# Two-layer, two-sequence transformer trunk with four gated attention branches

A Trainium2 kernel in Tile, and a series of changes to it. Each change is traced through the code, then its result is given.

The kernel runs `layer` for two layers and two sequences, each held as eight [128, 512] feature blocks, and passes layer 0's result to layer 1 through DRAM tiles in `saved`. Most matmul operands are split into a rounded F32R half and a remainder half, so that a few TensorE products accumulated in PSUM banks stand in for an fp32 product. Each layer normalises its input, projects it, runs dilated, latent, dense and windowed attention, merges the gated branches, and adds the residual. ScalarE does copies, exponentials and tanh, VectorE the elementwise work, and GPSIMD the remainder halves of weights, the folded sums and the cross-partition reductions. All SBUF and PSUM buffers are tagged pool tiles with a fixed number of slots per tag, and the semaphores are generated from tracked reads and writes of those tiles.

## The inputs

The reference program's inputs, by name, type and shape:

~~~text
x_prompt: float32 [1, 512, 1024]
x_sample: float32 [1, 512, 1024]
norm_in: float32 [2, 1024]
w_in: float32 [2, 1024, 8096]
a_q_norm: float32 [2, 256]
w_q_up: float32 [2, 256, 384]
a_kv_norm: float32 [2, 128]
w_kv_up: float32 [2, 128, 512]
b_q_norm: float32 [2, 64]
b_k_norm: float32 [2, 64]
c_sink: float32 [2, 4]
w_branch: float32 [2, 4, 256, 1024]
w_out: float32 [2, 1024, 1024]
final_norm: float32 [1024]
~~~

## The kernel

This version passes the check below.

~~~python
import numpy as np
import concourse.bass as bass
import concourse.tile as tile
from concourse import bass_isa, mybir
from concourse._compat import with_exitstack
F32 = mybir.dt.float32
F32R = mybir.dt.float32r
AF = mybir.ActivationFunctionType
ALU = mybir.AluOpType
RED = bass_isa.ReduceOp
P = 128
T = 512
DM = 1024
NK = DM // P
DEPTH = 2
EPS = 1e-6
NEG = -1e30
SC_A = 96.0**-0.5
SC = 64.0**-0.5
T_D, T_A, T_B, T_C, T_Z, N_T = 0, 12, 15, 19, 23, 31
@with_exitstack
def trunk(ctx, tc, x0, x1, wp, wr, wu, wm, wo, vec, rope, msk, eye, y0, y1):
    nc = tc.nc
    sb = ctx.enter_context(tc.tile_pool(name="sb", bufs=1))
    pp = ctx.enter_context(tc.tile_pool(name="pp", bufs=1, space=bass.MemoryType.PSUM))
    dr = ctx.enter_context(tc.tile_pool(name="dr", bufs=1, space=bass.MemoryType.DRAM))
    mm, act = nc.tensor.matmul, nc.scalar.activation
    tt, stt = nc.vector.tensor_tensor, nc.vector.scalar_tensor_tensor
    ptt = nc.gpsimd.tensor_tensor
    uid = [0]
    def new(tag, shape, dt=F32, bufs=1):
        uid[0] += 1
        return sb.tile(shape, dt, tag=tag, name=f"{tag}_{uid[0]}", bufs=bufs)
    def bank(tag, bufs):
        uid[0] += 1
        return pp.tile([P, T], F32, tag=tag, name=f"{tag}_{uid[0]}", bufs=bufs)
    def pmm():
        return bank("mm", 3)
    def pss():
        return bank("ss", 2)
    def pso():
        return bank("so", 2)
    def pmi():
        return bank("mi", 1)
    def f(ap):
        return ap.bitcast(F32)
    ident = new("ident", [P, P])
    nc.sync.dma_start(out=ident, in_=eye)
    vecs = new("vecs", [P, vec.shape[1]])
    nc.sync.dma_start(out=vecs, in_=vec)
    def vcol(l, j):
        c = l * 24 + j
        return vecs[:, c : c + 1]
    ones = vecs[:, 56:57]
    heads = vecs[:, 57:59]
    phalf = vecs[:, 59:60]
    tabs = {}
    def load_tabs():
        for n, name in enumerate(("cos", "sin", "bcos", "bsin", "atab")):
            tabs[name] = new(name, [P, T])
            nc.sync.dma_start(out=tabs[name], in_=rope[n])
        tabs["band"] = new("band", [P, 384])
        nc.sync.dma_start(out=tabs["band"], in_=msk[:, 0:384])
        tabs["tri"] = new("tri", [P, 384])
        nc.sync.dma_start(out=tabs["tri"], in_=msk[:, 384:768])
        tabs["blk"] = new("blk", [P, P])
        nc.sync.dma_start(out=tabs["blk"], in_=msk[:, 768:896])
    def piece(src, n):
        raw = new("wr", [P, 640], F32, 3)
        nc.sync.dma_start(out=raw[:, :n], in_=src)
        hi = new("wh", [P, 640], F32R, 4)
        nc.scalar.copy(out=hi[:, :n], in_=raw[:, :n])
        lo = new("wl", [P, 640], F32R, 4)
        ptt(out=lo[:, :n], in0=raw[:, :n], in1=f(hi[:, :n]), op=ALU.subtract)
        return hi, lo
    def mm3(ps, wh, wl, xh, xl, first, last):
        mm(ps, wh, xh, start=first, stop=False)
        mm(ps, wh, xl, start=False, stop=False)
        mm(ps, wl, xh, start=False, stop=last)
    def project(ps, src, xn, extra=None):
        for h in range(2):
            wh, wl = piece(src[h], src[h].shape[-1])
            for k in range(4):
                s = slice(k * P, (k + 1) * P)
                x = xn[4 * h + k]
                mm3(ps, wh[:, s], wl[:, s], x[:, 0, :], x[:, 1, :], h + k == 0, h * k == 3)
            if extra is not None:
                pb, yy = extra
                s = slice(4 * P, 5 * P)
                mm3(pb, wh[:, s], wl[:, s], yy[h][:, 0, :], yy[h][:, 1, :], h == 0, h == 1)
    def split(hi, lo, src):
        nc.scalar.copy(out=hi, in_=src)
        tt(out=lo, in0=src, in1=f(hi), op=ALU.subtract)
    def rstd_rows(st, n, dim):
        ms = new("ms", [P, 8], F32, 2)
        nc.vector.tensor_scalar(out=ms[:, :n], in0=st, scalar1=1.0 / dim, scalar2=EPS, op0=ALU.mult, op1=ALU.add)
        rs = new("rstd", [P, 8], F32, 2)
        ptt(out=rs[:, :n], in0=ms[:, :n], in1=phalf.to_broadcast([P, n]), op=ALU.pow)
        return rs
    def across(rs):
        ps = pmi()
        for j in range(4):
            nc.tensor.transpose(ps[:, j * P : (j + 1) * P], rs[:, j : j + 1].to_broadcast([P, P]), ident)
        return ps
    def row_sums(tiles, moving, n):
        st = pmi()
        for j in range(4):
            for i, sq in enumerate(tiles):
                mm(st[:, j * n : (j + 1) * n], sq[:, j * P : (j + 1) * P], moving, start=i == 0, stop=i == len(tiles) - 1)
        return st[:, : 4 * n]
    def norm_rows(xk):
        acc = new("rx", [P, T], F32, 3)
        for k in range(NK):
            if k == 0:
                nc.scalar.square(out=acc, in_=xk[k])
                continue
            sq = new("rs", [P, T], F32, 3)
            nc.scalar.square(out=sq, in_=xk[k])
            tt(out=acc, in0=acc, in1=sq, op=ALU.add)
        return rstd_rows(row_sums([acc], ones, 1), 4, DM)
    def rotary(ps, rows, cos, sin, g=None, gs=None):
        a, b = rows
        x = new("rx", [P, T], F32, 3)
        xs = new("rs", [P, T], F32, 3)
        if g is None:
            tt(out=x[a:b], in0=ps[a:b], in1=cos[a:b], op=ALU.mult)
        else:
            stt(out=x[a:b], in0=ps[a:b], scalar=g[a:b], in1=cos[a:b], op0=ALU.mult, op1=ALU.mult)
        for c in range(a, b, 32):
            o = c ^ 32
            nc.scalar.copy(out=xs[c : c + 32], in_=ps[o : o + 32])
        if gs is None:
            tt(out=xs[a:b], in0=xs[a:b], in1=sin[a:b], op=ALU.mult)
        else:
            stt(out=xs[a:b], in0=xs[a:b], scalar=gs[a:b], in1=sin[a:b], op0=ALU.mult, op1=ALU.mult)
        tt(out=x[a:b], in0=x[a:b], in1=xs[a:b], op=ALU.add)
        return x
    def perm(ap, dil):
        if dil == 1:
            return ap
        return ap.rearrange("p (c i) -> p i c", c=dil)
    def nat(ap, dil):
        if dil == 1:
            return ap
        return ap.rearrange("p (i c) -> p i c", c=dil)
    def nat_c(ap, dil):
        return ap.rearrange("p (i c) -> p c i", c=dil)
    def pack_q(x, dil=1):
        q = new("qk", [P, 2, T], F32R, 8)
        for h in range(2):
            a = 64 * h
            o = 64 - a
            nc.scalar.copy(out=perm(q[a : a + 64, h, :], dil), in_=nat(x[a : a + 64], dil))
            tt(out=perm(q[o : o + 64, h, :], dil), in0=nat(x[a : a + 64], dil), in1=f(perm(q[a : a + 64, h, :], dil)), op=ALU.subtract)
        return q
    def pack_k(x, a, dil=1):
        k = new("qk", [P, 2, T], F32R, 8)
        own = 0 if a == 0 else 1
        src = nat(x[a : a + 64], dil)
        hi = perm(k[a : a + 64, own, :], dil)
        nc.scalar.copy(out=hi, in_=src)
        o = 64 - a
        nc.scalar.copy(out=perm(k[o : o + 64, 1 - own, :], dil), in_=src)
        tt(out=perm(k[o : o + 64, own, :], dil), in0=src, in1=f(hi), op=ALU.subtract)
        tt(out=perm(k[a : a + 64, 1 - own, :], dil), in0=src, in1=f(hi), op=ALU.subtract)
        return k
    def pack_v(ps):
        v = new("v", [P, 4, P], F32R, 5)
        split(v[:, :, 0:64], v[:, :, 64:128], ps)
        return v
    def flip(src, rows):
        ps = pmi()
        a, b = rows
        n = b - a
        for j in range(4):
            nc.tensor.transpose(ps[:, j * n : (j + 1) * n], src[a:b, j * P : (j + 1) * P], ident[a:b, a:b])
        return ps[:, : 4 * n].rearrange("p (j d) -> p j d", j=4)
    def head_norm(ps, x):
        sq = new("rs", [P, T], F32, 3)
        nc.scalar.square(out=sq, in_=ps)
        rs = rstd_rows(row_sums([sq], heads, 2), 8, 64)
        ex = new("rs", [P, T], F32, 3)
        nc.vector.tensor_copy(
            out=ex.rearrange("p (g d) -> p g d", d=64),
            in_=rs.rearrange("p (g o) -> p g o", o=1).to_broadcast([P, 8, 64]),
        )
        rp = pmi()
        for j in range(4):
            nc.tensor.transpose(rp[:, j * P : (j + 1) * P], ex[:, j * P : (j + 1) * P], ident)
        tt(out=x, in0=x, in1=rp, op=ALU.mult)
    def halves(w):
        n = w.shape[-1]
        hi = new("ph", [P, T], F32R, 6)
        lo = new("ph", [P, T], F32R, 6)
        split(hi[:, :n], lo[:, :n], w)
        return hi[:, :n], lo[:, :n]
    def top(t):
        m = new("mr", [P, T], F32, 4)
        nc.gpsimd.partition_all_reduce(m, t, P, RED.max)
        return m
    def total(t):
        s = new("mr", [P, T], F32, 4)
        nc.gpsimd.partition_all_reduce(s, t, P, RED.add)
        return s
    def finish(y, rows, o, acc=None):
        a, b = rows
        u = new("u", [P, T], F32, 2)
        if acc is None:
            nc.scalar.copy(out=u[a:b], in_=o[64:128])
            tt(out=y[a:b], in0=o[0:64], in1=u[a:b], op=ALU.add)
    def gate(y, r0, r1, z, l):
        nc.scalar.copy(out=r0[64:128], in_=r1[64:128])
        nc.vector.reciprocal(out=r0, in_=r0)
        stt(out=r0, in0=z, scalar=0.5, in1=r0, op0=ALU.mult, op1=ALU.mult)
        tt(out=y, in0=y, in1=r0, op=ALU.mult)
        out = new("y", [P, 2, T], F32R, 3)
        split(out[:, 0, :], out[:, 1, :], y)
        return out
    def silu(ps):
        t = new("th", [P, T], F32, 2)
        act(out=t, in_=ps, func=AF.Tanh, scale=0.5)
        z = new("z", [P, T], F32, 2)
        stt(out=z, in0=t, scalar=1.0, in1=ps, op0=ALU.add, op1=ALU.mult)
        return z
    def soft(s, m, pieces):
        for a, b, ma, mb in pieces:
            tt(out=s[:, a:b], in0=s[:, a:b], in1=m[:, ma:mb], op=ALU.subtract)
    def dense_head(scores, v, scale):
        s = new("s", [P, 4 * T], F32, 2)
        for j in range(4):
            ps = pss()
            scores(ps, j)
            act(out=s[:, j * T : (j + 1) * T], in_=ps, func=AF.Copy, scale=scale)
        t = new("mr", [P, T], F32, 4)
        tt(out=t, in0=s[:, 0:T], in1=s[:, T : 2 * T], op=ALU.max)
        for j in (2, 3):
            tt(out=t, in0=t, in1=s[:, j * T : (j + 1) * T], op=ALU.max)
        m = top(t)
        for c in range(2):
            w = s[:, c * 2 * T : (c + 1) * 2 * T]
            w3 = w.rearrange("p (j q) -> p j q", j=2)
            tt(out=w3, in0=w3, in1=m.rearrange("p (o q) -> p o q", o=1).to_broadcast([P, 2, T]), op=ALU.subtract)
            act(out=w, in_=w, func=AF.Exp)
        t = new("mr", [P, T], F32, 4)
        ptt(out=t, in0=s[:, 0:T], in1=s[:, T : 2 * T], op=ALU.add)
        for j in (2, 3):
            ptt(out=t, in0=t, in1=s[:, j * T : (j + 1) * T], op=ALU.add)
        o = pso()
        for j in range(4):
            w = s[:, j * T : (j + 1) * T]
            ph, pl = halves(w)
            mm(o, v[:, j, :], ph, start=j == 0, stop=False)
            mm(o, v[:, j, :], pl, start=False, stop=j == 3)
        return o, total(t)
    def pair_scores(ps, k, ks, q):
        mm(ps, k[:, 0, ks], q, start=True, stop=False)
        mm(ps, k[:, 1, ks], q, start=False, stop=True)
    def dense_pair(q, k, v, z, l):
        y = new("yf", [P, T], F32, 1)
        rr = []
        for h in range(2):
            def scores(ps, j, h=h):
                pair_scores(ps, k, slice(j * P, (j + 1) * P), q[:, h, :])
            o, rs = dense_head(scores, v, SC)
            finish(y, (64 * h, 64 * h + 64), o)
            rr.append(rs)
        return gate(y, rr[0], rr[1], z, l)
    C_OFF = (0, 256, 640, 1024, 1280)
    C_Q = ((0, 256), (0, 384), (128, 512), (256, 512))
    C_M = ((128, 384), (0, 384), (0, 384), (0, 256))
    def window_pair(q, k, v, z, l, sink):
        ss = [new("s", [P, 4 * T], F32, 2) for _ in range(2)]
        for j in range(4):
            a, b = C_Q[j]
            ks = slice(j * P, (j + 1) * P)
            ma, mb = C_M[j]
            if b - a == 256:
                ps = pss()
                pair_scores(ps.rearrange("p (h q) -> p h q", h=2), k, ks, q[:, :, a:b])
                got = [ps[:, 0:256], ps[:, 256:512]]
            else:
                got = []
                for h in range(2):
                    ps = pss()
                    pair_scores(ps[:, : b - a], k, ks, q[:, h, a:b])
                    got.append(ps[:, : b - a])
            for h in range(2):
                stt(out=ss[h][:, C_OFF[j] : C_OFF[j + 1]], in0=got[h], scalar=SC, in1=tabs["tri"][:, ma:mb], op0=ALU.mult, op1=ALU.add)
        y = new("yf", [P, T], F32, 1)
        rr = []
        for h in range(2):
            s = ss[h]
            def fold(eng, op):
                t = new("mr", [P, T], F32, 4)
                eng(out=t[:, 0:256], in0=s[:, 0:256], in1=s[:, 256:512], op=op)
                eng(out=t[:, 256:512], in0=s[:, 1024:1280], in1=s[:, 768:1024], op=op)
                eng(out=t[:, 256:384], in0=t[:, 256:384], in1=s[:, 512:640], op=op)
                eng(out=t[:, 128:256], in0=t[:, 128:256], in1=s[:, 640:768], op=op)
                return t
            m = top(fold(tt, ALU.max))
            nc.vector.tensor_scalar(out=m, in0=m, scalar1=sink[h], scalar2=None, op0=ALU.max)
            for j in range(4):
                a, b = C_Q[j]
                w = s[:, C_OFF[j] : C_OFF[j + 1]]
                tt(out=w, in0=w, in1=m[:, a:b], op=ALU.subtract)
            for c in (0, 640):
                act(out=s[:, c : c + 640], in_=s[:, c : c + 640], func=AF.Exp)
            act(out=m, in_=m, func=AF.Exp, scale=-1.0, bias=sink[h])
            t = fold(ptt, ALU.add)
            o = pso()
            for n, j in enumerate((1, 2, 0, 3)):
                a, b = C_Q[j]
                w = s[:, C_OFF[j] : C_OFF[j + 1]]
                ph, pl = halves(w)
                mm(o[:, a:b], v[:, j, :], ph, start=n == 0, stop=False, skip_group_check=True)
                mm(o[:, a:b], v[:, j, :], pl, start=False, stop=n == 3, skip_group_check=True)
            finish(y, (64 * h, 64 * h + 64), o)
            rs = total(t)
            tt(out=rs, in0=rs, in1=m, op=ALU.add)
            rr.append(rs)
        return gate(y, rr[0], rr[1], z, l)
    D_Q = ((0, 256), (256, 512), (64, 320), (192, 448))
    D_K = (0, 3, 1, 2)
    def dilated_pair(qs, ks_, vs, z, l):
        ss = [new("s", [P, 4 * T], F32, 2) for _ in range(2)]
        band, blk = tabs["band"], tabs["blk"]
        moff = (128, 0, 64, 64)
        for n in range(4):
            a, b = D_Q[n]
            j = D_K[n]
            ps = pss()
            pair_scores(ps.rearrange("p (h q) -> p h q", h=2), ks_[0], slice(j * P, (j + 1) * P), qs[0][:, :, a:b])
            for h in range(2):
                stt(out=ss[h][:, n * 256 : n * 256 + 256], in0=ps[:, h * 256 : h * 256 + 256], scalar=SC, in1=band[:, moff[n] : moff[n] + 256], op0=ALU.mult, op1=ALU.add)
        for gi in (1, 2):
            mask = (band[:, 128:256] if gi == 1 else blk).rearrange("p (o q) -> p o q", o=1).to_broadcast([P, 2, P])
            for half in range(2):
                ps = pss()
                for c in range(2):
                    sl = slice((half * 2 + c) * P, (half * 2 + c + 1) * P)
                    pair_scores(ps[:, c * 256 : c * 256 + 256].rearrange("p (h q) -> p h q", h=2), ks_[gi], sl, qs[gi][:, :, sl])
                p4 = ps.rearrange("p (c h q) -> p c h q", c=2, h=2)
                base = 512 + gi * 512 + half * 256
                for h in range(2):
                    stt(out=ss[h][:, base : base + 256].rearrange("p (c q) -> p c q", c=2), in0=p4[:, :, h, :], scalar=SC, in1=mask, op0=ALU.mult, op1=ALU.add)
        rr, tots = [], []
        for h in range(2):
            s = ss[h]
            s4, s16 = s[:, 1024:1536], s[:, 1536:2048]
            def fold(eng, op):
                t = new("mr", [P, T], F32, 4)
                eng(out=nat(t, 4), in0=nat(s[:, 0:512], 4), in1=perm(s4, 4), op=op)
                eng(out=nat(t, 16), in0=nat(t, 16), in1=perm(s16, 16), op=op)
                eng(out=t[:, 64:320], in0=t[:, 64:320], in1=s[:, 512:768], op=op)
                eng(out=t[:, 192:448], in0=t[:, 192:448], in1=s[:, 768:1024], op=op)
                return t
            m = top(fold(tt, ALU.max))
            tt(out=s[:, 0:512], in0=s[:, 0:512], in1=m, op=ALU.subtract)
            tt(out=s[:, 512:768], in0=s[:, 512:768], in1=m[:, 64:320], op=ALU.subtract)
            tt(out=s[:, 768:1024], in0=s[:, 768:1024], in1=m[:, 192:448], op=ALU.subtract)
            act(out=s[:, 0:1024], in_=s[:, 0:1024], func=AF.Exp)
            for gi, dil in ((1, 4), (2, 16)):
                w = s[:, 512 + gi * 512 : 1024 + gi * 512]
                w3 = w.rearrange("p (c i) -> p c i", c=dil)
                tt(out=w3, in0=w3, in1=nat_c(m, dil), op=ALU.subtract)
            act(out=s[:, 1024:2048], in_=s[:, 1024:2048], func=AF.Exp)
            tots.append(fold(ptt, ALU.add))
        acc = []
        for h in range(2):
            s = ss[h]
            o = pso()
            for n, jj in enumerate((0, 1, 2, 3)):
                a, b = D_Q[jj]
                if jj % 2 == 0:
                    ph, pl = halves(s[:, jj * 256 : jj * 256 + 512])
                pc = (jj % 2) * 256
                mm(o[:, a:b], vs[0][:, D_K[jj], :], ph[:, pc : pc + 256], start=n == 0, stop=False, skip_group_check=True)
                mm(o[:, a:b], vs[0][:, D_K[jj], :], pl[:, pc : pc + 256], start=False, stop=n == 3, skip_group_check=True)
            ac = new("u", [P, T], F32, 2)
            nc.scalar.copy(out=ac, in_=o)
            acc.append(ac)
        for gi, dil in ((1, 4), (2, 16)):
            for half in range(2):
                base = 512 + gi * 512 + half * 256
                ph = new("ph", [P, T], F32R, 6)
                pl = new("ph", [P, T], F32R, 6)
                ph4 = ph.rearrange("p (c h q) -> p c h q", c=2, h=2)
                pl4 = pl.rearrange("p (c h q) -> p c h q", c=2, h=2)
                for h in range(2):
                    w = ss[h][:, base : base + 256].rearrange("p (c q) -> p c q", c=2)
                    nc.scalar.copy(out=ph4[:, :, h, :], in_=w)
                    tt(out=pl4[:, :, h, :], in0=w, in1=f(ph4[:, :, h, :]), op=ALU.subtract)
                o = pso()
                for c in range(2):
                    sl = slice(c * 256, c * 256 + 256)
                    mm(o[:, sl], vs[gi][:, half * 2 + c, :], ph[:, sl], start=True, stop=False)
                    mm(o[:, sl], vs[gi][:, half * 2 + c, :], pl[:, sl], start=False, stop=True)
                for h in range(2):
                    if gi == 1:
                        ov = o.rearrange("p (c h q) -> p c h q", c=2, h=2)[:, :, h, :]
                        av = nat_c(acc[h], 4)[:, half * 2 : half * 2 + 2, :]
                        tt(out=av, in0=ov, in1=av, op=ALU.add)
                    else:
                        for c in range(2):
                            ov = o[:, c * 256 + h * 128 : c * 256 + h * 128 + 128].rearrange("p (c i) -> p c i", c=4)
                            b0 = (half * 2 + c) * 4
                            av = nat_c(acc[h], 16)[:, b0 : b0 + 4, :]
                            tt(out=av, in0=ov, in1=av, op=ALU.add)
        y = new("yf", [P, T], F32, 1)
        for h in range(2):
            d = 64 * h
            nc.scalar.copy(out=y[d : d + 64], in_=acc[h][64:128] if h == 0 else acc[h][0:64])
            tt(out=y[d : d + 64], in0=y[d : d + 64], in1=acc[h][d : d + 64], op=ALU.add)
            rr.append(total(tots[h]))
        return gate(y, rr[0], rr[1], z, l)
    saved = [None, None]
    def layer(l, q_, xin, last_out):
        xt = []
        if l == 0:
            xv = [xin[:, h * 4 : h * 4 + 4, :] for h in range(2)]
        else:
            xv = [saved[q_][:, h * 4 : h * 4 + 4, :] for h in range(2)]
        for h in range(2):
            xl = new("s", [P, 4 * T], F32, 2)
            nc.sync.dma_start(out=xl.rearrange("p (k t) -> p k t", k=4), in_=xv[h])
            xt += [xl[:, k * T : (k + 1) * T] for k in range(4)]
        rs = norm_rows(xt)
        bc = across(rs)
        xn = []
        for k in range(NK):
            t = xt[k]
            stt(out=t, in0=t, scalar=vcol(l, k), in1=bc, op0=ALU.mult, op1=ALU.mult)
            x = new(f"xn{k}", [P, 2, T], F32R)
            split(x[:, 0, :], x[:, 1, :], t)
            xn.append(x)
        if not tabs:
            load_tabs()
        cos, sin, bcos, bsin, atab = (tabs[n] for n in ("cos", "sin", "bcos", "bsin", "atab"))
        def ptile(n):
            ps = pmm()
            project(ps, wp[l, n], xn)
            return ps
        def zpair(i, g):
            return silu(ptile(T_Z + 2 * i + g))
        merged = [None] * NK
        ys = {}
        def proj_d(g):
            qs = []
            qs.append(pack_q(rotary(ptile(T_D + 6 * g), (0, P), cos, sin), 1))
            x = rotary(ptile(T_D + 6 * g + 1), (0, P), cos, sin)
            k1 = pack_k(x, 0, 1)
            k4 = pack_k(x, 64, 4)
            ps = ptile(T_D + 6 * g + 2)
            vt = new("rs", [P, T], F32, 3)
            nc.scalar.copy(out=vt[64:128], in_=ps[64:128])
            x = rotary(ps, (0, 64), cos, sin)
            k16 = pack_k(x, 0, 16)
            v1 = pack_v(flip(vt, (64, 128)))
            qs.append(pack_q(rotary(ptile(T_D + 6 * g + 3), (0, P), cos, sin), 4))
            qs.append(pack_q(rotary(ptile(T_D + 6 * g + 4), (0, P), cos, sin), 16))
            ps = ptile(T_D + 6 * g + 5)
            vt = new("rs", [P, T], F32, 3)
            nc.scalar.copy(out=perm(vt[0:64], 4), in_=nat(ps[0:64], 4))
            nc.scalar.copy(out=perm(vt[64:128], 16), in_=nat(ps[64:128], 16))
            vp = flip(vt, (0, P))
            v4 = pack_v(vp[:, :, 0:64])
            v16 = pack_v(vp[:, :, 64:128])
            return qs, [k1, k4, k16], [v1, v4, v16]
        def proj_pairs(base, ct, st, norms=None):
            out_q = []
            for g in range(2):
                ps = ptile(base + g)
                if norms is None:
                    x = rotary(ps, (0, P), ct, st)
                else:
                    x = rotary(ps, (0, P), ct, st, norms[0], norms[1])
                    head_norm(ps, x)
                out_q.append(pack_q(x))
            ps = ptile(base + 2)
            if norms is None:
                x = rotary(ps, (0, P), ct, st)
            else:
                x = rotary(ps, (0, P), ct, st, norms[2], norms[3])
                head_norm(ps, x)
            ks = [pack_k(x, 0), pack_k(x, 64)]
            ps = ptile(base + 3)
            vt = new("rs", [P, T], F32, 3)
            nc.scalar.copy(out=vt, in_=ps)
            vp = flip(vt, (0, P))
            vs = [pack_v(vp[:, :, 64 * g : 64 * g + 64]) for g in range(2)]
            return out_q, ks, vs
        def latents():
            lat = []
            xq = []
            sqs = []
            for j in range(2):
                ps = ptile(T_A + j)
                x = new("rx", [P, T], F32, 3)
                nc.scalar.copy(out=x, in_=ps)
                sq = new("rs", [P, T], F32, 3)
                nc.scalar.square(out=sq, in_=ps)
                xq.append(x)
                sqs.append(sq)
            bc = across(rstd_rows(row_sums(sqs, ones, 1), 4, 256))
            for j in range(2):
                stt(out=xq[j], in0=xq[j], scalar=vcol(l, 8 + j), in1=bc, op0=ALU.mult, op1=ALU.mult)
                t = new("qk", [P, 2, T], F32R, 8)
                split(t[:, 0, :], t[:, 1, :], xq[j])
                lat.append(t)
            ps = ptile(T_A + 2)
            x = new("rx", [P, T], F32, 3)
            nc.scalar.copy(out=x, in_=ps)
            sq = new("rs", [P, T], F32, 3)
            nc.scalar.square(out=sq, in_=ps)
            bc = across(rstd_rows(row_sums([sq], ones, 1), 4, 128))
            stt(out=x, in0=x, scalar=vcol(l, 10), in1=bc, op0=ALU.mult, op1=ALU.mult)
            t = new("qk", [P, 2, T], F32R, 8)
            split(t[:, 0, :], t[:, 1, :], x)
            lat.append(t)
            ps = pmm()
            wh, wl = piece(wr[l], 512)
            for k in range(NK):
                s = slice(k * 64, (k + 1) * 64)
                mm3(ps[0:64], wh[:, s], wl[:, s], xn[k][:, 0, :], xn[k][:, 1, :], k == 0, k == NK - 1)
            x = new("rx", [P, T], F32, 3)
            xs = new("rs", [P, T], F32, 3)
            tt(out=x[64:96], in0=ps[0:32], in1=atab[0:32], op=ALU.mult)
            tt(out=xs[64:96], in0=ps[32:64], in1=atab[32:64], op=ALU.mult)
            tt(out=x[64:96], in0=x[64:96], in1=xs[64:96], op=ALU.add)
            kr = new("qk", [P, 2, T], F32R, 8)
            split(kr[64:96, 0, :], kr[64:96, 1, :], x[64:96])
            return lat, kr
        def up(h, lat, kr):
            wh, wl = piece(wu[l, h], 384)
            ps = pmm()
            for k in range(2):
                s = slice(k * P, (k + 1) * P)
                mm3(ps, wh[:, s], wl[:, s], lat[k][:, 0, :], lat[k][:, 1, :], k == 0, k == 1)
            x = new("rx", [P, T], F32, 3)
            xs = new("rs", [P, T], F32, 3)
            nc.scalar.copy(out=x[0:64], in_=ps[0:64])
            tt(out=x[64:96], in0=ps[64:96], in1=atab[64:96], op=ALU.mult)
            tt(out=xs[64:96], in0=ps[96:128], in1=atab[96:128], op=ALU.mult)
            tt(out=x[64:96], in0=x[64:96], in1=xs[64:96], op=ALU.add)
            q = new("qk", [P, 2, T], F32R, 8)
            split(q[0:96, 0, :], q[0:96, 1, :], x[0:96])
            ps = pmm()
            mm3(ps, wh[:, 256:384], wl[:, 256:384], lat[2][:, 0, :], lat[2][:, 1, :], True, True)
            k = new("qk", [P, 2, T], F32R, 8)
            split(k[0:64, 0, :], k[0:64, 1, :], ps[0:64])
            nc.scalar.copy(out=k[64:96, :, :], in_=f(kr[64:96, :, :]))
            vt = new("rs", [P, T], F32, 3)
            nc.scalar.copy(out=vt[0:64], in_=ps[64:128])
            v = pack_v(flip(vt, (0, 64)))
            return q, k, v
        def latent_pair(g, lat, kr, z):
            y = new("yf", [P, T], F32, 1)
            rr = []
            for h in range(2):
                q, k, v = up(2 * g + h, lat, kr)
                def scores(ps, j, q=q, k=k):
                    s = slice(j * P, (j + 1) * P)
                    mm3(ps, k[0:96, 0, s], k[0:96, 1, s], q[0:96, 0, :], q[0:96, 1, :], True, True)
                o, rs = dense_head(scores, v, SC_A)
                finish(y, (64 * h, 64 * h + 64), o)
                rr.append(rs)
            return gate(y, rr[0], rr[1], z, l)
        def merge(i, yy):
            for m in range(NK):
                ps, pb = pmm(), pmm()
                project(ps, wm[l, i, m], xn, (pb, yy))
                th = new("th", [P, T], F32, 2)
                act(out=th, in_=ps, func=AF.Tanh, scale=0.5)
                if merged[m] is None:
                    merged[m] = new(f"mg{m}", [P, T], F32)
                    stt(out=merged[m], in0=th, scalar=1.0, in1=pb, op0=ALU.add, op1=ALU.mult)
                else:
                    stt(out=th, in0=th, scalar=1.0, in1=pb, op0=ALU.add, op1=ALU.mult)
                    tt(out=merged[m], in0=merged[m], in1=th, op=ALU.add)
        d0 = proj_d(0)
        z0 = zpair(3, 0)
        yd0 = dilated_pair(*d0, z0, l)
        d1 = proj_d(1)
        z1 = zpair(3, 1)
        yd1 = dilated_pair(*d1, z1, l)
        lat, kr = latents()
        ya = []
        za = [zpair(0, 0)]
        ya.append(latent_pair(0, lat, kr, za[0]))
        merge(3, [yd0, yd1])
        ya.append(latent_pair(1, lat, kr, zpair(0, 1)))
        qb, kb, vb = proj_pairs(T_B, bcos, bsin, [vcol(l, j) for j in (11, 12, 13, 14)])
        yb = [dense_pair(qb[g], kb[g], vb[g], zpair(1, g), l) for g in range(2)]
        merge(0, ya)
        qc, kc, vc = proj_pairs(T_C, cos, sin)
        yc = [window_pair(qc[g], kc[g], vc[g], zpair(2, g), l, [vcol(l, 16 + 2 * g), vcol(l, 17 + 2 * g)]) for g in range(2)]
        merge(1, yb)
        merge(2, yc)
        ms = []
        for m in range(NK):
            t = new("qk", [P, 2, T], F32R, 8)
            act(out=t[:, 0, :], in_=merged[m], func=AF.Copy, scale=0.5)
            stt(out=t[:, 1, :], in0=merged[m], scalar=0.5, in1=f(t[:, 0, :]), op0=ALU.mult, op1=ALU.subtract)
            ms.append(t)
        res = []
        if l < DEPTH - 1:
            saved[q_] = dr.tile([P, NK, T], F32, tag=f"x{q_}", name=f"x{q_}")
        for m in range(NK):
            old = new("u", [P, T], F32, 2)
            nc.sync.dma_start(out=old, in_=xin[:, m, :] if l == 0 else saved_in[q_][:, m, :])
            ps = pmm()
            project(ps, wo[l, m], ms)
            x = new(f"mg{m}", [P, T], F32)
            tt(out=x, in0=ps, in1=old, op=ALU.add)
            res.append(x)
            if l < DEPTH - 1:
                nc.sync.dma_start(out=saved[q_][:, m, :], in_=x)
        if l == DEPTH - 1:
            bc = across(norm_rows(res))
            for k in range(NK):
                stt(out=res[k], in0=res[k], scalar=vecs[:, 48 + k : 49 + k], in1=bc, op0=ALU.mult, op1=ALU.mult)
                nc.sync.dma_start(out=last_out[:, k, :], in_=res[k])
    saved_in = saved
    for l in range(DEPTH):
        for q_, (xin, yout) in enumerate(((x0, y0), (x1, y1))):
            layer(l, q_, xin, yout)
def _constants():
    f32 = np.float32
    pos = np.arange(T, dtype=f32)
    def tab(p, half):
        fr = np.power(f32(10000.0), (-np.arange(half, dtype=f32) * f32(2.0) / f32(2 * half)).astype(f32)).astype(f32)
        ang = (fr[:, None] * p[None, :]).astype(f32)
        return np.cos(ang.astype(np.float64)).astype(f32), np.sin(ang.astype(np.float64)).astype(f32)
    c, s = tab(pos, 32)
    cos = np.concatenate([c, c, c, c])
    sin = np.concatenate([-s, s, -s, s])
    rows, cols = (pos // 64).astype(f32), (pos % 64).astype(f32)
    cr, sr = tab(rows, 16)
    cc, sc = tab(cols, 16)
    bc, bs = np.concatenate([cr, cc]), np.concatenate([sr, sc])
    bcos = np.concatenate([bc, bc, bc, bc])
    bsin = np.concatenate([-bs, bs, -bs, bs])
    ca, sa = tab(pos, 16)
    a = np.concatenate([ca, ca, -sa, sa])
    atab = np.concatenate([a, a])
    rope = np.ascontiguousarray(np.stack([cos, sin, bcos, bsin, atab]))
    k = np.arange(P)[:, None]
    u = np.arange(384)[None, :]
    band = np.where(np.abs(u - 128 - k) <= 64, 0.0, NEG).astype(f32)
    d = np.arange(384)[None, :] - 128 - k
    tri = np.where(np.abs(d) <= 128, 0.0, NEG).astype(f32)
    blk = np.where(k // 32 == np.arange(P)[None, :] // 32, 0.0, NEG).astype(f32)
    return rope, np.ascontiguousarray(np.concatenate([band, tri, blk], axis=1)), np.eye(P, dtype=f32)
def _columns():
    a0, b0, c0, d0, z0, g0 = 0, 416, 928, 1440, 2976, 4000
    run = np.arange
    tiles = []
    for g in range(2):
        base = [d0 + 512 * i for i in range(3)]
        q = [b + 128 * g + run(128) for b in base]
        k = [b + 256 + 64 * g + run(64) for b in base]
        v = [b + 384 + 64 * g + run(64) for b in base]
        tiles += [q[0], np.concatenate([k[0], k[1]]), np.concatenate([k[2], v[0]]), q[1], q[2], np.concatenate([v[1], v[2]])]
    tiles += [a0 + 128 * i + run(128) for i in range(3)]
    ax = _axial()
    axp = np.concatenate([ax, 64 + ax])
    tiles += [b0 + axp, b0 + 128 + axp, b0 + 256 + axp, b0 + 384 + run(128)]
    tiles += [c0 + 128 * i + run(128) for i in range(4)]
    tiles += [z0 + 128 * i + run(128) for i in range(8)]
    kr = a0 + 384 + run(32)
    krs = np.concatenate([kr, kr[16:], kr[:16]])
    return np.concatenate(tiles), krs, g0
def _axial():
    h = np.arange(16)
    return np.concatenate([h, 32 + h, 16 + h, 48 + h])
def _tiles(w, n):
    kk = w.shape[0] // P // 2
    return w.reshape(2, kk, P, n, P).transpose(3, 0, 2, 1, 4).reshape(n, 2, P, kk * P)
def kernel(x_prompt, x_sample, norm_in, w_in, a_q_norm, w_q_up, a_kv_norm, w_kv_up,
           b_q_norm, b_k_norm, c_sink, w_branch, w_out, final_norm):
    import concourse.bacc as _bacc
    import concourse.tile as _tile
    from concourse.bass_utils import run_bass_kernel_spmd as _run
    con = np.ascontiguousarray
    (x_prompt, x_sample, norm_in, w_in, a_q_norm, w_q_up, a_kv_norm, w_kv_up, b_q_norm, b_k_norm, c_sink, w_branch,
     w_out, final_norm) = (np.asarray(a) for a in (
         x_prompt, x_sample, norm_in, w_in, a_q_norm, w_q_up, a_kv_norm, w_kv_up, b_q_norm, b_k_norm, c_sink,
         w_branch, w_out, final_norm))
    cols, krs, g0 = _columns()
    rope, msk, eye = _constants()
    def packed(x):
        return con(x[0].T.reshape(NK, P, T).transpose(1, 0, 2))
    wp = con(np.stack([_tiles(w_in[l][:, cols], N_T) for l in range(DEPTH)]))
    wr = con(np.stack([w_in[l][:, krs].reshape(NK, P, 64).transpose(1, 0, 2).reshape(P, NK * 64) for l in range(DEPTH)]))
    wm = np.empty((DEPTH, 4, NK, 2, P, 640), w_in.dtype)
    wu = np.empty((DEPTH, 4, P, 384), w_in.dtype)
    for l in range(DEPTH):
        for i in range(4):
            wm[l, i, ..., :512] = _tiles(w_in[l][:, g0 + i * DM : g0 + (i + 1) * DM], NK)
            wm[l, i, ..., 512:] = _tiles(w_branch[l, i], NK)
            rp = 96 * i + 64 + np.arange(32)
            qc = np.concatenate([96 * i + np.arange(96), rp[16:], rp[:16]])
            wu[l, i, :, :256] = w_q_up[l][:, qc].reshape(2, P, P).transpose(1, 0, 2).reshape(P, 256)
            wu[l, i, :, 256:] = w_kv_up[l][:, 128 * i : 128 * (i + 1)]
    wo = con(np.stack([_tiles(w_out[l], NK) for l in range(DEPTH)]))
    vec = np.zeros((P, 60), x_prompt.dtype)
    ax = _axial()
    sw = np.arange(64) ^ 32
    for l in range(DEPTH):
        v = vec[:, 24 * l : 24 * (l + 1)]
        v[:, 0:8] = norm_in[l].reshape(NK, P).T
        v[:, 8:10] = a_q_norm[l].reshape(2, P).T
        v[:, 10] = a_kv_norm[l]
        for j, g in enumerate((b_q_norm[l], b_k_norm[l])):
            v[:, 11 + 2 * j] = np.tile(g[ax], 2)
            v[:, 12 + 2 * j] = np.tile(g[ax][sw], 2)
        v[:, 16:20] = c_sink[l][None, :]
    vec[:, 48:56] = final_norm.reshape(NK, P).T
    vec[:, 56] = 1.0
    vec[:64, 57] = 1.0
    vec[64:, 58] = 1.0
    vec[:, 59] = -0.5
    arrays = {"x0": packed(x_prompt), "x1": packed(x_sample), "wp": wp, "wr": wr, "wu": wu, "wm": wm, "wo": wo,
              "vec": vec, "rope": rope, "msk": msk, "eye": eye}
    nc = _bacc.Bacc("TRN2", target_bir_lowering=False, num_devices=1)
    args = [nc.dram_tensor(k, a.shape, mybir.dt.from_np(a.dtype), kind="ExternalInput").ap() for k, a in arrays.items()]
    outs = [nc.dram_tensor(n, (P, NK, T), F32, kind="ExternalOutput").ap() for n in ("y0", "y1")]
    with _tile.TileContext(nc, schedule_with_timeline_sim=True) as tc:
        trunk(tc, *args, *outs)
    got = _run(nc, [arrays], core_ids=[0]).results[0]
    def unpacked(n):
        return con(np.asarray(got[n]).reshape(P, NK, T).transpose(2, 1, 0).reshape(1, T, DM))
    return unpacked("y0"), unpacked("y1")
~~~

## The check

Each version is built for the chip and then run in the instruction-level simulator with its race detector on. The run must end, and the outputs must be finite and agree with the reference within bounds. A version can fail by a data race (a PSUM bank conflict among them), a semaphore race, a deadlock, NaN or inf, wrong values, a read of memory that it has not written, or a refusal by the build. The simulator fills memory that was never written with NaN and refuses most reads of bytes that still belong to an earlier tile. Tile gives a tile its slot at its first write; tiles of one tag take their slots in the order in which the code first writes them, while other ready work may be reordered; a deadlock over slots is found when the kernel is built.

## Change 1, to the kernel above

~~~diff
--- before.py
+++ after.py
@@ -51,9 +51,13 @@
     def vcol(l, j):
         c = l * 24 + j
         return vecs[:, c : c + 1]
-    ones = vecs[:, 56:57]
-    heads = vecs[:, 57:59]
     phalf = vecs[:, 59:60]
+    ones = new("ones", [P, P])
+    nc.vector.memset(ones, 1.0)
+    heads = new("heads", [P, P])
+    nc.vector.memset(heads, 0.0)
+    for h in range(2):
+        nc.vector.memset(heads[64 * h : 64 * h + 64, 64 * h : 64 * h + 64], 1.0)
     tabs = {}
     def load_tabs():
         for n, name in enumerate(("cos", "sin", "bcos", "bsin", "atab")):
~~~

The change replaces the `ones` and `heads` columns of `vecs` with two [P, P] tiles filled by memset, `heads` being block-diagonal, and leaves every caller as it was. Two things are to be checked: whether each `moving` operand in `row_sums` has the column count of its `st` slice, and whether the 1.0 memsets of `heads` land after its 0.0 memset.

`norm_rows` calls `row_sums([acc], ones, 1)`, so n is 1 and `moving` is the whole `ones` tile. The matmul there writes `st[:, j * n : (j + 1) * n]`, one column. The Trainium skill's page "TensorE: Matmul & The Clock Gate" gives a matmul as `lhsT.T @ rhs`, so the output has as many columns as the moving operand. `ones` is now `[P, P]`, which makes 128 columns against a destination of 1, and the instruction cannot be built.

`heads` carries the same fault: `head_norm` passes it with n = 2, which is 128 columns against 2. The `ones` case is met first, because `layer` runs `norm_rows(xt)` before any projection, while `head_norm` is reached only from `proj_pairs(T_B, ...)`.

The three memsets of `heads` are all on `nc.vector`. The 0.0 memset covers the whole tile, and each 1.0 memset overlaps it on a 64 by 64 block. Those are tracked writes after a write, so the ones land last. That place holds, but the build stops at the first matmul of `row_sums`.

Verdict: the build refuses it.

Result: the version was refused by the build.

~~~text
AssertionError: matmul output free dimension mismatch: expected 128 (rhs free dimension), but got 1
  line 630, in trunk: layer(l, q_, xin, yout)
  line 431, in layer: rs = norm_rows(xt)
  line 124, in norm_rows: return rstd_rows(row_sums([acc], ones, 1), 4, DM)
  line 113, in row_sums: mm(st[:, j * n : (j + 1) * n], sq[:, j * P : (j + 1) * P], moving, start=i == 0, stop=i == len(tiles) - 1)
~~~

## Change 2, to the kernel above

This one passes the check and is taken as given; later changes start from it.

~~~diff
--- before.py
+++ after.py
@@ -44,6 +44,8 @@
         return bank("mi", 1)
     def f(ap):
         return ap.bitcast(F32)
+    def r(ap):
+        return ap.bitcast(F32R)
     ident = new("ident", [P, P])
     nc.sync.dma_start(out=ident, in_=eye)
     vecs = new("vecs", [P, vec.shape[1]])
~~~

## Change 3, on top of change 2

~~~diff
--- before.py
+++ after.py
@@ -313,9 +313,11 @@
             for n, j in enumerate((1, 2, 0, 3)):
                 a, b = C_Q[j]
                 w = s[:, C_OFF[j] : C_OFF[j + 1]]
-                ph, pl = halves(w)
-                mm(o[:, a:b], v[:, j, :], ph, start=n == 0, stop=False, skip_group_check=True)
-                mm(o[:, a:b], v[:, j, :], pl, start=False, stop=n == 3, skip_group_check=True)
+                ph = new("ph", [P, T], F32R, 3)
+                nc.scalar.copy(out=ph[:, : b - a], in_=w)
+                tt(out=r(w), in0=w, in1=f(ph[:, : b - a]), op=ALU.subtract)
+                mm(o[:, a:b], v[:, j, :], ph[:, : b - a], start=n == 0, stop=False, skip_group_check=True)
+                mm(o[:, a:b], v[:, j, :], r(w), start=False, stop=n == 3, skip_group_check=True)
             finish(y, (64 * h, 64 * h + 64), o)
             rs = total(t)
             tt(out=rs, in0=rs, in1=m, op=ALU.add)
@@ -323,6 +325,8 @@
         return gate(y, rr[0], rr[1], z, l)
     D_Q = ((0, 256), (256, 512), (64, 320), (192, 448))
     D_K = (0, 3, 1, 2)
+    D_M = ((64, 320), (0, 256), (0, 256), (0, 256))
+    D_M = ((64, 320), (0, 256), (0, 256), (0, 256))
     def dilated_pair(qs, ks_, vs, z, l):
         ss = [new("s", [P, 4 * T], F32, 2) for _ in range(2)]
         band, blk = tabs["band"], tabs["blk"]
@@ -373,11 +377,15 @@
             o = pso()
             for n, jj in enumerate((0, 1, 2, 3)):
                 a, b = D_Q[jj]
+                w = s[:, jj * 256 : jj * 256 + 256]
                 if jj % 2 == 0:
-                    ph, pl = halves(s[:, jj * 256 : jj * 256 + 512])
+                    ph = new("ph", [P, T], F32R, 3)
+                    w2 = s[:, jj * 256 : jj * 256 + 512]
+                    nc.scalar.copy(out=ph, in_=w2)
+                    tt(out=r(w2), in0=w2, in1=f(ph), op=ALU.subtract)
                 pc = (jj % 2) * 256
                 mm(o[:, a:b], vs[0][:, D_K[jj], :], ph[:, pc : pc + 256], start=n == 0, stop=False, skip_group_check=True)
-                mm(o[:, a:b], vs[0][:, D_K[jj], :], pl[:, pc : pc + 256], start=False, stop=n == 3, skip_group_check=True)
+                mm(o[:, a:b], vs[0][:, D_K[jj], :], r(w), start=False, stop=n == 3, skip_group_check=True)
             ac = new("u", [P, T], F32, 2)
             nc.scalar.copy(out=ac, in_=o)
             acc.append(ac)
~~~

The change writes low halves over the weights in `s` through `r(w)` and `r(w2)`, in `window_pair` and the first product of `dilated_pair`, and requests `ph` there with three buffers. Two things are to be checked: whether `fold(ptt, ALU.add)` reads the weights before they are overwritten, and whether tag `ph` admits `bufs` of 3 here and 6 in `halves` and the later `dilated_pair` loop.

In `window_pair`, `t = fold(ptt, ALU.add)` stands above the loop that writes `r(w)`, and its GPSIMD adds read all 1280 used columns of `s`. In `dilated_pair`, `tots.append(fold(ptt, ALU.add))` is traced for both heads before the product loop, where `r(w2)` covers columns 0:512 and then 512:1024. `r` is a bitcast onto the same bytes, so each VectorE subtract is a tracked write after those reads and waits for them. The sums see the full weights, and this place holds.

`layer` reaches `dilated_pair(*d0, z0, l)` before any other user of `ph`. Its first product makes four requests, two per head, as `new("ph", [P, T], F32R, 3)`. The `for gi, dil` loop below then asks the same pool for `ph = new("ph", [P, T], F32R, 6)`. One tag is one set of slots, and it cannot hold both 3 and 6, so the build stops at that line.

`halves` also still says 6. It is now called only from `dense_head`, first reached in `latent_pair`, so its conflict comes later.

Verdict: the build refuses it.

Result: the version was refused by the build.

~~~text
AssertionError: In a pool, same tags must have the same bufs, align_bytes and offset, but bufs 6 != 3 or align_bytes 32 != 32 or offset None != None for ph
  line 636, in trunk: layer(l, q_, xin, yout)
  line 592, in layer: yd0 = dilated_pair(*d0, z0, l)
  line 395, in dilated_pair: ph = new("ph", [P, T], F32R, 6)
  line 33, in new: return sb.tile(shape, dt, tag=tag, name=f"{tag}_{uid[0]}", bufs=bufs)
~~~

## Change 4, on top of change 2

~~~diff
--- before.py
+++ after.py
@@ -605,11 +605,12 @@
             stt(out=t[:, 1, :], in0=merged[m], scalar=0.5, in1=f(t[:, 0, :]), op0=ALU.mult, op1=ALU.subtract)
             ms.append(t)
         res = []
+        old_x = xin if l == 0 else saved[q_]
         if l < DEPTH - 1:
             saved[q_] = dr.tile([P, NK, T], F32, tag=f"x{q_}", name=f"x{q_}")
         for m in range(NK):
             old = new("u", [P, T], F32, 2)
-            nc.sync.dma_start(out=old, in_=xin[:, m, :] if l == 0 else saved_in[q_][:, m, :])
+            nc.scalar.dma_start(out=old, in_=old_x[:, m, :])
             ps = pmm()
             project(ps, wo[l, m], ms)
             x = new(f"mg{m}", [P, T], F32)
~~~

The change binds the residual source to `old_x` before `saved[q_]` is reassigned and issues the loads of `old` from the scalar queue instead of sync. Two things are to be checked: whether `old_x` names the layer's own input for each `l` and `q_`, and whether each scalar-queue load is ordered after the stores into `saved[q_]` and the release of its `u` slot.

At l = 0 `old_x` is `xin`. At l = 1 it is `saved[q_]`, the DRAM tile that layer 0 stored for the same `q_`. The reassignment below runs only under `l < DEPTH - 1`, which is l = 0, where `old_x` is already bound to `xin`. So `old_x` is always the tensor that `xv` was cut from.

The eight sync-queue stores into `saved[q_][:, m, :]` write a pool tile that the layer 1 loads read. The Trainium skill's page "DMA: Bandwidth & Descriptors" says that only a completion semaphore orders dependent DMAs. The tracked read after write supplies that wait for the scalar queue too.

Tag `u` has two slots, so within the loop `old` for m + 2 needs the release that follows `tt(out=x, in0=ps, in1=old, op=ALU.add)` for m. That add depends on weight copies on ScalarE, the queue that now issues the load. Those copies and the add precede the load in the code, and the load is not ready until the slot is released. It queues behind what it awaits, and no circle closes. The first two loads wait in the same way for the `u` tiles of the last `window_pair`, whose copies and adds in `finish` also come earlier in the code.

Verdict: it passes the check.

Result: the version passed the check.

## Change 5, on top of change 2

~~~diff
--- before.py
+++ after.py
@@ -313,9 +313,11 @@
             for n, j in enumerate((1, 2, 0, 3)):
                 a, b = C_Q[j]
                 w = s[:, C_OFF[j] : C_OFF[j + 1]]
-                ph, pl = halves(w)
-                mm(o[:, a:b], v[:, j, :], ph, start=n == 0, stop=False, skip_group_check=True)
-                mm(o[:, a:b], v[:, j, :], pl, start=False, stop=n == 3, skip_group_check=True)
+                ph = new("ph", [P, T], F32R, 4)
+                nc.scalar.copy(out=ph[:, : b - a], in_=w)
+                tt(out=r(w), in0=w, in1=f(ph[:, : b - a]), op=ALU.subtract)
+                mm(o[:, a:b], v[:, j, :], ph[:, : b - a], start=n == 0, stop=False, skip_group_check=True)
+                mm(o[:, a:b], v[:, j, :], r(w), start=False, stop=n == 3, skip_group_check=True)
             finish(y, (64 * h, 64 * h + 64), o)
             rs = total(t)
             tt(out=rs, in0=rs, in1=m, op=ALU.add)
@@ -323,6 +325,8 @@
         return gate(y, rr[0], rr[1], z, l)
     D_Q = ((0, 256), (256, 512), (64, 320), (192, 448))
     D_K = (0, 3, 1, 2)
+    D_M = ((64, 320), (0, 256), (0, 256), (0, 256))
+    D_M = ((64, 320), (0, 256), (0, 256), (0, 256))
     def dilated_pair(qs, ks_, vs, z, l):
         ss = [new("s", [P, 4 * T], F32, 2) for _ in range(2)]
         band, blk = tabs["band"], tabs["blk"]
@@ -373,19 +377,23 @@
             o = pso()
             for n, jj in enumerate((0, 1, 2, 3)):
                 a, b = D_Q[jj]
+                w = s[:, jj * 256 : jj * 256 + 256]
                 if jj % 2 == 0:
-                    ph, pl = halves(s[:, jj * 256 : jj * 256 + 512])
+                    ph = new("ph", [P, T], F32R, 4)
+                    w2 = s[:, jj * 256 : jj * 256 + 512]
+                    nc.scalar.copy(out=ph, in_=w2)
+                    tt(out=r(w2), in0=w2, in1=f(ph), op=ALU.subtract)
                 pc = (jj % 2) * 256
                 mm(o[:, a:b], vs[0][:, D_K[jj], :], ph[:, pc : pc + 256], start=n == 0, stop=False, skip_group_check=True)
-                mm(o[:, a:b], vs[0][:, D_K[jj], :], pl[:, pc : pc + 256], start=False, stop=n == 3, skip_group_check=True)
+                mm(o[:, a:b], vs[0][:, D_K[jj], :], r(w), start=False, stop=n == 3, skip_group_check=True)
             ac = new("u", [P, T], F32, 2)
             nc.scalar.copy(out=ac, in_=o)
             acc.append(ac)
         for gi, dil in ((1, 4), (2, 16)):
             for half in range(2):
                 base = 512 + gi * 512 + half * 256
-                ph = new("ph", [P, T], F32R, 6)
-                pl = new("ph", [P, T], F32R, 6)
+                ph = new("ph", [P, T], F32R, 4)
+                pl = new("ph", [P, T], F32R, 4)
                 ph4 = ph.rearrange("p (c h q) -> p c h q", c=2, h=2)
                 pl4 = pl.rearrange("p (c h q) -> p c h q", c=2, h=2)
                 for h in range(2):
@@ -408,7 +416,7 @@
                             b0 = (half * 2 + c) * 4
                             av = nat_c(acc[h], 16)[:, b0 : b0 + 4, :]
                             tt(out=av, in0=ov, in1=av, op=ALU.add)
-        y = new("yf", [P, T], F32, 1)
+        y = new("yf", [P, T], F32, 2)
         for h in range(2):
             d = 64 * h
             nc.scalar.copy(out=y[d : d + 64], in_=acc[h][64:128] if h == 0 else acc[h][0:64])
~~~

The change overwrites weights in `s` with their low halves in `window_pair` and `dilated_pair`, requesting `ph` with four buffers there and `yf` with two in `dilated_pair`. Two things are to be checked: whether tags `ph` and `yf` admit these `bufs` beside the 6 and 1 requested elsewhere, and whether `fold(ptt, ALU.add)` reads the weights before `r(w)` and `r(w2)` are written.

Both tags live in pool `sb`, where one tag is one set of slots with a single `bufs`. `layer` calls `dilated_pair` first. There every request for `ph` says 4, in the first product and in the `gi` loop, and `y = new("yf", [P, T], F32, 2)` follows. The second `dilated_pair` call repeats these numbers, and `latents()` uses neither tag. Then `latent_pair(0, lat, kr, za[0])` opens with `y = new("yf", [P, T], F32, 1)`. The tag already has two slots, so the build stops there.

`ph` holds a second fault, because `halves` still says 6. It is met later: `latent_pair` requests `yf` on its first line and reaches `halves` only through `dense_head`, after `up`.

In `window_pair`, `t = fold(ptt, ALU.add)` precedes the loop with `r(w)`. In `dilated_pair`, `tots.append(fold(ptt, ALU.add))` precedes both `r(w2)` writes, on columns 0:512 and 512:1024. The bitcast covers the same bytes, so each subtract is a tracked write after those reads. That place holds, but the conflict over `yf` ends the build.

Verdict: the build refuses it.

Result: the version was refused by the build.

~~~text
AssertionError: In a pool, same tags must have the same bufs, align_bytes and offset, but bufs 1 != 2 or align_bytes 32 != 32 or offset None != None for yf
  line 636, in trunk: layer(l, q_, xin, yout)
  line 599, in layer: ya.append(latent_pair(0, lat, kr, za[0]))
  line 567, in latent_pair: y = new("yf", [P, T], F32, 1)
  line 33, in new: return sb.tile(shape, dt, tag=tag, name=f"{tag}_{uid[0]}", bufs=bufs)
~~~
